# A change to a kernel

A Trainium2 kernel in raw Bass. Each change is traced through the code before it is run; then its result is given, and at the end why.

## The inputs

From the reference program:

~~~python
D_MODEL = 1024
BATCH = 1
SEQ = 512
DEPTH = 2
CHUNK = 64
D_RWKV = D_MODEL // 2
HEAD_SIZE = 64
N_HEADS = D_RWKV // HEAD_SIZE
D_DECAY_LORA = max(32, int(round(1.8 * D_MODEL ** 0.5 / 32)) * 32)
D_AAA_LORA = max(32, int(round(1.8 * D_MODEL ** 0.5 / 32)) * 32)
D_MV_LORA = max(32, int(round(0.7 * D_MODEL ** 0.5 / 32)) * 32)
D_GATE_LORA = max(32, int(round(0.6 * D_MODEL ** 0.8 / 32)) * 32)
D_POOL = D_MODEL // 2
POOL_WINDOWS = (2, 4, 8, 16)
N_POOL_GROUPS = len(POOL_WINDOWS)
POOL_GROUP = D_POOL // N_POOL_GROUPS
D_FF = ((8 * D_MODEL // 3 + 255) // 256) * 256
N_SHIFT = 3 * D_RWKV + D_DECAY_LORA + D_AAA_LORA + D_GATE_LORA
N_IN = N_SHIFT + D_POOL + 2 * D_MODEL
N_MOD = 6 * D_MODEL
EPS_RMS = 1e-6
EPS_GN = 64e-5
GRID_W = 64
PLE_DIM = 256
EPS = 1e-6
GLA_HEADS = 4
GLA_DK = 128
GLA_DV = 256
GLA_KEY = GLA_HEADS * GLA_DK
GLA_VAL = GLA_HEADS * GLA_DV
GLA_RANK = 16
GLA_TAU = 16.0
GLA_CHUNK = 64
ATTN_HEADS = 8
ATTN_KV_HEADS = 2
HEAD_DIM = 128
def setup_inputs(seed=0):
    out = dict(first_inputs(seed))
    for name, value in second_inputs(seed + 1).items():
        if name != "x":
            out[name + "_2"] = value
    return out
def setup_inputs(seed=0):
    import zlib
    import numpy as np
    out = dict(_drawn_inputs(seed))
    spreads = {}
    factors = {'mu_v': 2.956,
     'w_up': 4.793,
     'a0': 4.62,
     'v0': 5.582,
     'lnx_b': 8.0,
     'g_q_norm_2': 8.0,
     'g_k_norm_2': 8.0}
    for name, (base, spread) in spreads.items():
        noise = np.random.default_rng([zlib.crc32(name.encode()), seed]).standard_normal(out[name].shape)
        drawn = base * np.exp(spread * noise) if base else spread * noise
        out[name] = __import__('jax').numpy.asarray(drawn.astype(out[name].dtype))
    for name, factor in factors.items():
        out[name] = (out[name] * factor).astype(out[name].dtype)
    return out
~~~

## The kernel

This version passes the check below. Parts that the changes do not touch are left out, as marked.

~~~python
from contextlib import ExitStack
import numpy as np
import concourse.bass as bass
from concourse import mybir
F32 = mybir.dt.float32
F32R = mybir.dt.float32r
ALU = mybir.AluOpType
ACT = mybir.ActivationFunctionType
AX = mybir.AxisListType
P = 128
T = 512
NCH = T // P
D = 1024
DT = D // P
DEPTH = 2
SLAB = 16
D_R = 512
ZPAD = 8
RT = D_R // P
HEAD = 64
NH = D_R // HEAD
HID = 2816
HT = HID // P
HALF = HT // 2
# ... lines 25 to 30 left out
GDV = 256
# ... lines 32 to 34 left out
LEVELS = (1, 2, 4, 8, 16, 32, 64)
# ... lines 36 to 50 left out
NCOL = 2 * W1C + 8 + 2 * W2C
K_ID, K_ONES, K_HEADS, K_ROT, K_STRICT, K_INCL, K_INCLREV, K_LEVEL = 0, 1, 2, 3, 4, 5, 6, 7
# ... lines 53 to 55 left out
class Signals:
    def __init__(self, nc, ctx, known):
        self.nc, self.ctx, self.known = nc, ctx, known
        self.sems, self.count, self.at = {}, {}, {}
    def sem(self, name):
        if name not in self.sems:
            self.sems[name] = self.ctx.enter_context(self.nc.semaphore(name))
            self.count[name] = 0
        return self.sems[name]
    def passed(self, name, key=None, by=1):
        self.sem(name)
        self.count[name] += by
        if key is not None:
            self.at[(name, key)] = self.count[name]
# ... lines 70 to 76 stand in the diff
        place = [nc.sbuf_base + (-nc.sbuf_base) % 64]
        def fixed(name, shape, dt=F32):
            o = place[0]
            place[0] += (int(np.prod(shape[1:])) * 4 + 31) // 32 * 32
            return nc.alloc_sbuf_tensor_at(name, shape, dt, offset=o)
# ... lines 82 to 87 left out
        col = fixed("col", [P, NCOL])
        kst = fixed("kst", [P, NK, P])
        inv_cnt = fixed("inv_cnt", [P, 4, 16])
        sml = fixed("sml", [P, 4, 512])
# ... lines 92 to 102 stand in the diff
            o = arena + int(kb * 1024)
            assert o + int(np.prod(shape[1:])) * 4 <= nc.sbuf_usable_end, name
            return nc.alloc_sbuf_tensor_at(name, shape, dt, offset=o)
# ... lines 106 to 120 left out
        mt = [ar(f"mt{g}", 68 + 2 * g, [P, 4, P]) for g in range(2)]
        mi = [ar(f"mi{g}", 72 + 2 * g, [P, 4, P]) for g in range(2)]
        gm = [ar(f"gm{g}", 76 + 2 * g, [P, 4, P]) for g in range(2)]
# ... lines 124 to 137 left out
        yb_hi = ar("yb_hi", 16, [P, 4, T], F32R)
        yb_lo = ar("yb_lo", 24, [P, 4, T], F32R)
        mx_lo = ar("mx_lo", 0, [P, DT, T], F32R)
        mx_hi = ar("mx_hi", 68, [P, DT, T], F32R)
        ssq = ar("ssq", 86, [P, T])
        sqt = ar("sqt", 88, [P, T])
        diag = ar("diag", 90, [P, NCH, P])
        nt = ar("nt", 92, [P, T])
        sq_ = [ssq, sqt]
# ... lines 147 to 155 stand in the diff
        rope_t = ar("rope_t", 0, [P, 2, T])
# ... lines 157 to 176 left out
        gate_st2 = ar("gate_st2", 0, [P, T])
# ... lines 178 to 203 left out
        slabs = []
        slab_end = {}
        jobs = {}
# ... lines 207 to 213 stand in the diff
            kind, l, m = job
# ... lines 215 to 217 left out
        sem, count, passed = sig.sem, sig.value, sig.passed
        def done(job):
            pool, n, _, _ = jobs[job]
            return sem(f"{pool}_done"), n + 1
        def bank_of(job):
            return psum[jobs[job][2]]
        def bank_read(job):
            return sem(f"bank{jobs[job][2]}_read")
        def turn(job):
# ... lines 227 to 232 stand in the diff
            seen = set()
            def begin(name, pool):
                n = used[pool]
                first, banks = BANKS[pool]
                b, uses = first + n % banks, n // banks
                if uses:
                    pe.wait_ge(sem(f"bank{b}_read"), uses)
                else:
                    sem(f"bank{b}_read")
                used[pool] += 1
                jobs[name] = (pool, n, b, uses)
                return psum[b]
            def done_sem(name):
                return sem(f"{jobs[name][0]}_done")
            def close(name):
                closed[name] = len(closed)
                for s in touched:
                    slab_end[s] = done(name)
                touched.clear()
# ... lines 252 to 278 left out
            def group(members, ready):
                banks = [begin(name, "lin") for name, _, _, _ in members]
                for k in range(DT):
                    pe.wait_ge(sem(ready(k)[0]), count(*ready(k)))
                    seen.add(ready(k))
                    for (name, matrix, l, m), bank in zip(members, banks):
# ... lines 285 to 288 left out
                        if k == DT - 1:
                            ins.then_inc(done_sem(name), 1)
# ... lines 291 to 294 left out
            def fill(n):
                for at in range(side["at"], min(side["at"] + n, DT * len(side["jobs"]))):
# ... lines 297 to 305 left out
                    if k == DT - 1:
# ... lines 307 to 326 stand in the diff
                    pe.wait_ge(sem(ready[0]), count(*ready))
                pe.matmul(bank[:], kst[:, which, :], src, start=True, stop=True).then_inc(done_sem(name), 1)
                close(name)
# ... lines 330 to 355 left out
            def wkv_chunk(l, c):
# ... lines 357 to 385 left out
                for v in range(1, len(LEVELS)):
                    last = v == len(LEVELS) - 1
                    for g in range(2):
# ... lines 389 to 396 left out
                        ins.then_inc(done_sem(name), 1)
                        close(name)
                    for g in range(2):
# ... lines 400 to 402 left out
                        if not last:
# ... lines 404 to 418 stand in the diff
                name = ("w0", l, c)
                bank = begin(name, "aux")
# ... lines 421 to 429 left out
                ins.then_inc(done_sem(name), 1)
# ... lines 431 to 435 left out
                for g in range(2):
                    pe.wait_ge(*moved(("mamt", l, c, g, len(LEVELS) - 1)))
# ... lines 438 to 444 left out
                if c < NCH - 1:
# ... lines 446 to 452 left out
                    ins.then_inc(done_sem(name), 1)
# ... lines 454 to 463 left out
                ins.then_inc(done_sem(name), 1)
# ... lines 465 to 473 stand in the diff
                for d in range(RT):
                    for name, rows, ready in ((("zw", l, d), slice(0, 64), ("tanh_ready", l)),
# ... lines 476 to 478 left out
                        pe.matmul(bank[:], sml[rows, 0, d * P:(d + 1) * P], wa[rows, :],
                                            start=True, stop=True).then_inc(done_sem(name), 1)
                        close(name)
                    if l:
                        name = ("zv", l, d)
                        bank = begin(name, "aux")
                        pe.wait_ge(sem("ps_ready"), count("ps_ready", (l, M_GLV)))
# ... lines 486 to 503 stand in the diff
                side_jobs([(("p", l, M_POOL + d), "w_in", l, M_POOL + d) for d in range(4)]
                          + [((n, l, m), "w_in", l, m0 + m) for m in range(DT) for n, m0 in (("ga", M_GA), ("gb", M_GB))])
# ... lines 506 to 508 left out
                for d in range(RT):
# ... lines 510 to 517 left out
                    pe.matmul(bank[:], sml[0:32, 2, d * P:(d + 1) * P], gl_s[0:32, 1, :],
                                        start=False, stop=True).then_inc(done_sem(name), 1)
                    close(name)
                for d in range(4):
# ... lines 522 to 524 left out
                    pe.matmul(bank[:], sml[:, 3, d * P:(d + 1) * P], zp[:, d, 16:528],
                                        start=True, stop=True).then_inc(done_sem(name), 1)
                    close(name)
                fill(4 * DT * (2 * DT + 4))
                for m in range(DT):
                    projection(("pa", l, m), "proj_a", l, m, lambda i: ("split_ready", ("ya", l, i)),
                               kt=RT, hi=ya_hi, lo=ya_lo)
                    projection(("pb", l, m), "proj_b", l, m, lambda i: ("split_ready", ("yb", l, i)),
                               kt=4, hi=yb_hi, lo=yb_lo)
# ... lines 534 to 539 stand in the diff
                for f in range(2):
                    for m in range(HALF):
                        mm = f * HALF + m
                        if mm > 1:
# ... lines 544 to 552 stand in the diff
                                   kt=HALF, hi=hid_hi, lo=hid_lo, k0=f * HALF)
            for l in range(DEPTH):
                block1(l)
            norm_sum(("nf", 0))
            def token_major(name, l, matrix, m0):
# ... lines 558 to 560 left out
                for t in range(NCH):
# ... lines 562 to 570 left out
                    ins.then_inc(done_sem(name + (t,)), 1)
# ... lines 572 to 650 left out
            def block2(l):
# ... lines 652 to 728 left out
                for f in range(2):
                    for m in range(HALF):
                        mm = f * HALF + m
# ... lines 732 to 751 left out
        def _(act):
            af = act.activation
            def load_small(l, which):
                act.dma_start(sml[:], small[l + 2 * which]).then_inc(sem("small_in"), 16)
                passed("small_in", (("b1", "b2")[which], l), by=16)
# ... lines 757 to 763 stand in the diff
            act.wait_ge(sem("c_ready"), passed("c_ready", 0))
            load_small(0, 0)
            act.wait_ge(sem("eps_ready"), count("eps_ready", 0))
            def col1(l, name, i):
                o = l * W1C + C1[name] + i
                return col[:, o:o + 1]
# ... lines 770 to 806 left out
            def gates_before(job, stage):
                while stored[0] < len(side_order) and closed[side_order[stored[0]]] < closed[job]:
                    gate = side_order[stored[0]]
                    act.wait_ge(*done(gate))
                    if stored[0]:
                        act.wait_ge(sem("gate_out"), 16 * stored[0])
                    ins = af(stage[:], bank_of(gate)[:], ACT.Copy if gate[0] == "p" else ACT.Sigmoid)
                    ins.then_inc(bank_read(gate), 1)
                    act.wait_ge(bank_read(gate), turn(gate))
                    act.dma_start(spilled(gate), stage[:]).then_inc(sem("gate_out"), 16)
                    passed("gate_out", gate, by=16)
                    stored[0] += 1
# ... lines 819 to 829 left out
            def block1(l):
# ... lines 831 to 928 left out
                act.wait_ge(sem("split_ready"), count("split_ready", ("ya", l, RT - 1)))
                for d in range(4):
                    job = ("pool", l, d)
                    if d >= 2:
                        act.wait_ge(sem("split_ready"), count("split_ready", ("yb", l, d - 2)))
# ... lines 934 to 940 left out
                for m in range(DT):
                    if m >= 2:
                        act.wait_ge(sem("split_ready"), count("split_ready", ("mx", l, m - 2)))
# ... lines 944 to 949 stand in the diff
                for f in range(2):
                    for m in range(HALF):
                        mm = f * HALF + m
                        job = (tag + "g", l, mm)
                        if mm >= 2:
                            act.wait_ge(sem("split_ready"), count("split_ready", (hid, l, (mm - 2) // HALF, (mm - 2) % HALF)))
                        act.wait_ge(*done(job))
                        af(hs[mm % 2][:, 0, :], bank_of(job)[:], ACT.Silu).then_inc(bank_read(job), 1)
# ... lines 958 to 962 left out
            def gla_in(l, h):
# ... lines 964 to 976 left out
                if h >= 2:
                    act.wait_ge(sem("split_ready"), count("split_ready", ("go", l, 2 * (h - 2) + 1)))
                for j in range(2):
# ... lines 980 to 982 left out
                    af(sg[h % 2][:, j, :], bank_of(job)[:], ACT.Silu).then_inc(bank_read(job), 1)
                    act.wait_ge(bank_read(job), turn(job))
            def gla_decay(l, h):
                flat = lambda t: t[:].rearrange("p c t -> p (c t)")
# ... lines 987 to 995 left out
                for i in range(2):
# ... lines 997 to 1002 stand in the diff
                    af(la[i][:], ln[i][:], ACT.Exp, scale=s).then_inc(sem("scalar_step"), 1)
# ... lines 1004 to 1055 left out
                act.wait_ge(sem("split_ready"), count("split_ready", ("go", l, DT - 1)))
# ... lines 1057 to 1093 left out
                act.wait_ge(sem("split_ready"), count("split_ready", ("ao", l, DT - 1)))
# ... lines 1095 to 1105 left out
                        act.wait_ge(sem("split_ready"), count("split_ready", ("h2", l, (mm - 2) // HALF, (mm - 2) % HALF)))
# ... lines 1107 to 1134 left out
        def _(dve):
            tt, ts, stt = dve.tensor_tensor, dve.tensor_scalar, dve.scalar_tensor_tensor
# ... lines 1137 to 1142 left out
                    ins.then_inc(sem("vector_step"), 1)
                    dve.wait_ge(sem("vector_step"), passed("vector_step"))
            dve.wait_ge(sem("const_in"), 64)
            def col1(l, name, i, n=1):
                o = l * W1C + C1[name] + i
                return col[:, o:o + n]
# ... lines 1149 to 1152 left out
                dve.tensor_copy(hi, src).then_inc(sem("vector_step"), 1)
                dve.wait_ge(sem("vector_step"), passed("vector_step"))
                tt(lo, src, hi.bitcast(F32), ALU.subtract).then_inc(sem("split_ready"), 1)
                dve.wait_ge(sem("split_ready"), passed("split_ready", key))
            def square_sum(src, first, key=None):
                if first:
                    tt(ssq[:], src, src, ALU.mult).then_inc(sem("vector_step"), 1)
                    dve.wait_ge(sem("vector_step"), passed("vector_step"))
                else:
                    tt(sqt[:], src, src, ALU.mult).then_inc(sem("vector_step"), 1)
                    dve.wait_ge(sem("vector_step"), passed("vector_step"))
# ... lines 1164 to 1168 left out
                        ins.then_inc(sem("vector_step"), 1)
                        dve.wait_ge(sem("vector_step"), passed("vector_step"))
            def inv_root(job, buf):
                dve.wait_ge(*moved(job))
                dve.reciprocal(buf, buf).then_inc(sem("vector_step"), 1)
                dve.wait_ge(sem("vector_step"), passed("vector_step"))
            def spread_root(key):
                dve.wait_ge(*moved(("norm", key)))
                dve.reciprocal(root4[:], root4[:]).then_inc(sem("vector_step"), 1)
                dve.wait_ge(sem("vector_step"), passed("vector_step"))
# ... lines 1179 to 1183 left out
            def normed_inputs(key, scale_of, shift_of=None):
                job = ("rs", key)
                rs = spread_root(key)
                for i in range(DT + 1):
# ... lines 1188 to 1195 left out
                    if i:
# ... lines 1197 to 1199 left out
                        if shift_of:
                            ins = stt(in_lo[:, j, :], nts[j % 2][:], shift_of(j), hi, ALU.add, ALU.subtract)
                        else:
# ... lines 1203 to 1217 stand in the diff
                ins = stt(gsc[:, 0:8], mod[:, 8:16], 1.0, col1(l, "norm1_g", 0, 8), ALU.add, ALU.mult)
                ins.then_inc(sem("vector_step"), 1)
                dve.wait_ge(sem("vector_step"), passed("vector_step"))
                ts(omk[:, 0:4], col1(l, "k_a", 0, 4), -1.0, 1.0, ALU.mult, ALU.add).then_inc(sem("vector_step"), 1)
                dve.wait_ge(sem("vector_step"), passed("vector_step"))
                ts(omk[:, 4:8], col1(l, "lnx_g", 0, 4), -1.0, None, ALU.mult).then_inc(sem("vector_step"), 1)
                dve.wait_ge(sem("vector_step"), passed("vector_step"))
# ... lines 1225 to 1230 left out
                        ins.then_inc(sem("vector_step"), 1)
                        dve.wait_ge(sem("vector_step"), passed("vector_step"))
                normed_inputs(("n1", l), lambda i: gsc[:, i:i + 1], lambda i: mod[:, i:i + 1])
                def shift(m, n, dst):
                    dve.wait_ge(*moved(("p", l, m)))
                    z = zbuf[n % 2]
                    tt(dst, z[:, ZPAD - 1:ZPAD - 1 + T], z[:, ZPAD:ZPAD + T], ALU.subtract).then_inc(sem("vector_step"), 1)
                    dve.wait_ge(sem("vector_step"), passed("vector_step"))
                    stt(dst, dst, col1(l, "mu", m), z[:, ZPAD:ZPAD + T], ALU.mult, ALU.add).then_inc(sem("ps_ready"), 1)
                    dve.wait_ge(sem("ps_ready"), passed("ps_ready", (l, m)))
# ... lines 1241 to 1251 stand in the diff
                    ins = ts(qr[:, d, 0, :], k_f[:, d, :], col1(l, "k_k", d), None, ALU.mult)
                    ins.then_inc(sem("vector_step"), 1)
                    dve.wait_ge(sem("vector_step"), passed("vector_step"))
# ... lines 1255 to 1257 left out
                    ins.then_inc(sem("vector_step"), 1)
                    dve.wait_ge(sem("vector_step"), passed("vector_step"))
                    tt(k_f[:, d, :], k_f[:, d, :], nv[:], ALU.mult).then_inc(sem("vector_step"), 1)
                    dve.wait_ge(sem("vector_step"), passed("vector_step"))
                    for c in range(NCH):
                        cs = slice(c * P, (c + 1) * P)
                        dve.tensor_tensor_scan(lcum[:, d, cs], kst[:, K_ONES, :], sgw[:, d, cs], 0.0,
                                                  ALU.mult, ALU.add).then_inc(sem("vector_step"), 1)
                        dve.wait_ge(sem("vector_step"), passed("vector_step"))
                    lcd = lcum[:, d, :].rearrange("p (c t) -> p c t", c=NCH)
                    dve.tensor_copy(lmid[:, d, :], lcd[:, :, 63]).then_inc(sem("vector_step"), 1)
                    dve.wait_ge(sem("vector_step"), passed("vector_step"))
                    ins = tt(lcd, lcd, lmid[:, d, :].unsqueeze(2).to_broadcast([P, NCH, P]), ALU.subtract)
                    ins.then_inc(sem("vector_step"), 1)
                    dve.wait_ge(sem("vector_step"), passed("vector_step"))
# ... lines 1273 to 1279 stand in the diff
                dve.wait_ge(sem("vector_step"), passed("vector_step"))
                dve.memset(sscal[:, :, NCH - 1:NCH], 0.0).then_inc(sem("lcum_ready"), 1)
                dve.wait_ge(sem("lcum_ready"), passed("lcum_ready", l))
                for d in range(RT):
                    inv = tmp[:, d, :]
                    dve.wait_ge(*moved(("kk", l, d)))
                    ts(inv, inv, 1e-12, None, ALU.max).then_inc(sem("vector_step"), 1)
                    dve.wait_ge(sem("vector_step"), passed("vector_step"))
                    dve.reciprocal(inv, inv).then_inc(sem("vector_step"), 1)
                    dve.wait_ge(sem("vector_step"), passed("vector_step"))
                    tt(qr[:, d, 0, :], qr[:, d, 0, :], inv, ALU.mult).then_inc(sem("vector_step"), 1)
                    dve.wait_ge(sem("vector_step"), passed("vector_step"))
                    tt(b_f[:, d, :], b_f[:, d, :], qr[:, d, 0, :], ALU.mult).then_inc(sem("vector_step"), 1)
                    dve.wait_ge(sem("vector_step"), passed("vector_step"))
                    dve.wait_ge(sem("decay_ready"), count("decay_ready", (l, d)))
                    tt(qr[:, d, 0, :], qr[:, d, 0, :], sgw[:, d, :], ALU.mult).then_inc(sem("vector_step"), 1)
                    dve.wait_ge(sem("vector_step"), passed("vector_step"))
                    r = qr[:, d, 1, :]
                    shift(M_R + d, 7 + d, r)
                    stt(tmp[:, d, :], r, col1(l, "r_k", d), k_f[:, d, :], ALU.mult, ALU.mult).then_inc(sem("rk_ready"), 1)
# ... lines 1300 to 1306 stand in the diff
                    tt(k_f[:, d, :], k_f[:, d, :], lcum[:, d, :], ALU.mult).then_inc(sem("vector_step"), 1)
                    dve.wait_ge(sem("vector_step"), passed("vector_step"))
                    if l:
                        shift(M_V + d, 11 + d, nv[:])
                        tt(v_f[:, d, :], v_f[:, d, :], nv[:], ALU.subtract).then_inc(sem("vector_step"), 1)
                        dve.wait_ge(sem("vector_step"), passed("vector_step"))
                        tt(v_f[:, d, :], v_f[:, d, :], gate_v[:, d, :], ALU.mult).then_inc(sem("vector_step"), 1)
                        dve.wait_ge(sem("vector_step"), passed("vector_step"))
                        tt(v_f[:, d, :], v_f[:, d, :], nv[:], ALU.add).then_inc(sem("vector_step"), 1)
                        dve.wait_ge(sem("vector_step"), passed("vector_step"))
                    else:
                        shift(M_V + d, 11 + d, v_f[:, d, :])
                dve.memset(st[:], 0.0).then_inc(sem("wkv_in"), 1)
                dve.wait_ge(sem("wkv_in"), passed("wkv_in", l))
                for d in range(RT):
                    job = ("rk", l, d)
# ... lines 1323 to 1328 left out
                for d in range(RT):
# ... lines 1330 to 1332 left out
                    stt(y, bank_of(job)[:], 1.0 / HEAD, y, ALU.mult, ALU.subtract).then_inc(bank_read(job), 1)
# ... lines 1334 to 1337 left out
                    tt(y, y, yr[d % 2][:], ALU.mult).then_inc(sem("vector_step"), 1)
                    dve.wait_ge(sem("vector_step"), passed("vector_step"))
                    ins = ts(y, y, omk[:, 4 + d:5 + d], col1(l, "lnx_b", d), ALU.mult, ALU.add)
                    ins.then_inc(sem("vector_step"), 1)
                    dve.wait_ge(sem("vector_step"), passed("vector_step"))
                    tt(y, y, bonus[:, d, :], ALU.add).then_inc(sem("vector_step"), 1)
                    dve.wait_ge(sem("vector_step"), passed("vector_step"))
# ... lines 1345 to 1352 left out
                for m in range(DT):
# ... lines 1354 to 1359 left out
                    tt(mt_[0][:], mt_[0][:], mt_[1][:], ALU.add).then_inc(sem("vector_step"), 1)
                    dve.wait_ge(sem("vector_step"), passed("vector_step"))
# ... lines 1362 to 1369 left out
                ins = stt(gsc[:, 8:16], mod[:, 32:40], 1.0, col1(l, "norm2_g", 0, 8), ALU.add, ALU.mult)
                ins.then_inc(sem("vector_step"), 1)
                dve.wait_ge(sem("vector_step"), passed("vector_step"))
# ... lines 1373 to 1378 stand in the diff
                        dve.wait_ge(*moved(("fg", l, mm)))
                        job = ("fu", l, mm)
                        h = hs[mm % 2]
                        dve.wait_ge(*done(job))
                        tt(h[:, 1, :], h[:, 0, :], bank_of(job)[:], ALU.mult).then_inc(bank_read(job), 1)
# ... lines 1384 to 1391 stand in the diff
                        ins = stt(x[:, m, :], bank_of(job)[:], gate2[:, m:m + 1], x[:, m, :], ALU.mult, ALU.add)
# ... lines 1393 to 1397 left out
            def wkv_chunk(l, c):
                pair = kst[:, K_STRICT:K_INCL + 1, :]
# ... lines 1400 to 1410 left out
                            ins.then_inc(sem("vector_step"), 1)
                            dve.wait_ge(sem("vector_step"), passed("vector_step"))
                for g in range(2):
                    ins = tt(mt[g][:], units[:, 4 * g:4 * g + 4, 0, :], four(K_LEVEL), ALU.mult)
                    ins.then_inc(sem("vector_step"), 1)
                    dve.wait_ge(sem("vector_step"), passed("vector_step"))
                    tt(mt[g][:], four(K_ID), mt[g][:], ALU.subtract).then_inc(sem("mt_ready"), 1)
                    dve.wait_ge(sem("mt_ready"), passed("mt_ready", (l, c, g)))
                for v in range(1, len(LEVELS)):
# ... lines 1420 to 1423 left out
                    for g in range(2):
                        flat = lambda t: t[:].rearrange("p j t -> p (j t)")
                        if v < len(LEVELS) - 1:
                            job = ("mam", l, c, g, v)
# ... lines 1428 to 1439 stand in the diff
                    dve.wait_ge(*done(job))
# ... lines 1441 to 1451 left out
                            ins.then_inc(sem("vector_step"), 1)
                            dve.wait_ge(sem("vector_step"), passed("vector_step"))
# ... lines 1454 to 1458 left out
            def pool_windows(l):
                dve.wait_ge(*done(("y", l, NCH - 1)))
                dve.memset(zp[:, :, 0:16], 0.0).then_inc(sem("vector_step"), 1)
                dve.wait_ge(sem("vector_step"), passed("vector_step"))
                for i in range(2):
                    dve.memset(zs[i][:, 0:16], 0.0).then_inc(sem("vector_step"), 1)
                    dve.wait_ge(sem("vector_step"), passed("vector_step"))
                for d, win in enumerate(WINDOWS):
                    dve.wait_ge(sem("zp_in"), count("zp_in", (l, 3)))
                    src, span, n = zp[:, d, :], 1, 0
                    while span < win:
# ... lines 1470 to 1473 left out
                        src, span, n = dst, 2 * span, n + 1
# ... lines 1475 to 1540 left out
            def gla_core(l, h):
# ... lines 1542 to 1570 left out
                for n in range(NCH - 1):
# ... lines 1572 to 1574 left out
                    for i in range(2):
                        part = bank[:, i * GDV:(i + 1) * GDV]
                        c = n if i == 0 else NCH - 2 - n
                        src = part
                        if n:
# ... lines 1580 to 1586 left out
                            src = gs[i][:, n, :]
# ... lines 1588 to 1646 left out
            def block2(l):
# ... lines 1648 to 1708 left out
                for f in range(2):
                    for m in range(HALF):
                        mm = f * HALF + m
# ... lines 1712 to 1739 left out
        def _(pool):
            for s in range(len(slabs)):
# ... lines 1742 to 1747 left out
                pool.tensor_tensor(w_lo[j][:], raw[j][:], w_hi[j][:].bitcast(F32), ALU.subtract).then_inc(
# ... lines 1749 to 1772 stand in the diff
            for i in range(DT):
                sp.wait_ge(sem("x_done"), count("x_done", i))
                sp.dma_start(out[:, i, :], x[:, i, :]).then_inc(sem("out_stored"), 16)
            sp.wait_ge(sem("out_stored"), 16 * DT)
        return {**sig.at}, slabs
def constants():
# ... lines 1779 to 1796 left out
    rope = np.ascontiguousarray(np.stack([np.cos(full), np.sin(full)], 1).astype(f))
# ... lines 1798 to 1800 left out
def columns(vectors):
    parts = []
    for v in vectors:
        v = np.asarray(v).reshape(-1)
        parts.append(np.pad(v, (0, -v.size % P)).reshape(-1, P).T)
    return np.concatenate(parts, 1)
def kernel(**inputs):
# ... lines 1808 to 1810 left out
    mats, rope, cnt = constants()
    feature_major = lambda t: np.ascontiguousarray(t.T.reshape(-1, P, t.shape[0]).transpose(1, 0, 2))
    z = lambda *s: np.zeros(s, np.float32)
    cols, small = [], []
# ... lines 1815 to 1837 left out
    for l in range(DEPTH):
# ... lines 1839 to 1845 left out
        small.append(np.concatenate([up[:, None], feature_major(a["p_2"][l, 0]), z(P, 1, 512)], 1))
# ... lines 1847 to 1853 stand in the diff
        counts, slabs = emit(nc, known, *args)
        return nc, counts, slabs
    _, counts, slabs = build(None, 400)
    nc, _, slabs = build(counts, len(slabs))
    stream = np.zeros((len(slabs), P, SLAB, P), np.float32)
# ... lines 1859 to 1866 stand in the diff
    r = run_bass_kernel_spmd(nc, [arrays], core_ids=[0])
    got = r.results[0]["out"]
    return np.ascontiguousarray(got.transpose(2, 1, 0).reshape(1, T, D))
~~~

## The check

Each version is built for the chip and then run in the instruction-level simulator with its race detector on. The run must end, and the outputs must be finite and agree with the reference within bounds. A version can fail by a data race, a semaphore race, a deadlock, NaN or inf, wrong values, a read of memory that it has not written, or a refusal by the build. The simulator fills memory that was never written with NaN and refuses most reads of bytes that still belong to an earlier tile.

## Change 1, to the kernel above

~~~diff
--- before.py
+++ after.py
@@ -70,7 +70,7 @@
         return self.count[name]
     def value(self, name, key):
         return self.known[(name, key)] if self.known else 1
-def emit(nc, known, wstream, ada_slabs, xT, cT, cols, consts, rope, inv_count, small, out):
+def emit(nc, known, wstream, ada_slabs, xT, c_rows, cols, consts, rope, inv_count, small, out):
     with ExitStack() as ctx:
         sig = Signals(nc, ctx, known)
         psum = [ctx.enter_context(nc.psum_tensor(f"psum{i}", [P, 512], F32)) for i in range(8)]
@@ -92,11 +92,9 @@
         mod = fixed("mod", [P, 48])
         gsc = fixed("gsc", [P, 16])
         omk = fixed("omk", [P, 8])
-        c_act = fixed("c_act", [P, 8])
         gate2 = fixed("gate2", [P, 8])
         root4 = fixed("root4", [P, NCH])
         eps = fixed("eps", [P, 4])
-        ada_of = lambda mm: (2 * mm,) if mm < HT - 1 else (2 * mm, 2 * mm + 2, 2 * mm + 4)
         order1 = [M_WA, M_GL, M_GLV] + [m + d for m in (M_K, M_R, M_V) for d in range(RT)]
         arena = place[0]
         def ar(name, kb, shape, dt=F32):
@@ -147,9 +145,10 @@
         nts = [nt, sqt]
         gin = [[ar(f"gin{i}{j}", 40 + 4 * i + 2 * j, [P, T]) for j in range(2)] for i in range(2)]
         mt_ = [ar(f"mt_{i}", 48 + 2 * i, [P, T]) for i in range(2)]
-        ada_first = [ar(f"ada_first{i}", 8 * i, [P, SLAB, P]) for i in range(8)]
-        ada_0 = [ar(f"ada_0{i}", kb, [P, SLAB, P]) for i, kb in enumerate((32, 40, 82.25))]
-        ada_1 = [ar(f"ada_1{i}", kb, [P, SLAB, P]) for i, kb in enumerate((24, 72))]
+        c_act = ar("c_act", 82.25, [P, D])
+        ada_buf = {kb: ar(f"ada_at{kb}", kb, [P, 2, D]) for kb in (0, 8, 16, 24, 32, 40, 48, 56, 72)}
+        ada_order = ([(0, m, 8 * m) for m in range(8)] + [(0, 8 + m, (32, 40)[m % 2]) for m in range(16)]
+                     + [(1, m, (24, 72)[m % 2]) for m in range(24)])
         hid_hi = ar("hid_hi", 0, [P, HALF, T], F32R)
         hid_lo = ar("hid_lo", 40, [P, HALF, T], F32R)
         hs = [ar(f"hs{i}", 64 + 4 * i, [P, 2, T]) for i in range(2)]
@@ -207,7 +206,7 @@
         used = {"lin": 0, "bg": 0, "aux": 0}
         BANKS = {"lin": (0, 3), "bg": (3, 1), "aux": (4, 4)}
         closed = {}
-        ada_at = []
+        ada_issue = {}
         cursor = {"slab": None, "at": SLAB}
         spill = nc.dram_tensor("spill", (36 * DEPTH, P, T), F32).ap()
         def spilled(job):
@@ -227,6 +226,8 @@
             return jobs[job][3] + 1
         def moved(job):
             return bank_read(job), turn(job)
+        def half(t, b, second):
+            return t.rearrange("p (n s b) -> p n s b", s=2, b=b)[:, :, second, :]
         block = ctx.enter_context(nc.Block())
         @block.tensor
         def _(pe):
@@ -307,20 +308,6 @@
                         ins.then_inc(done_sem(name), 1)
                         close(name)
                     side["at"] = at + 1
-            def ada(l, m0, slots):
-                name = ("ada", l, m0)
-                n = len(ada_at)
-                buf = slots[(m0 // 2) % len(slots)]
-                ada_at.append((buf, l, m0, len(slabs)))
-                bank = begin(name, "lin")
-                pe.wait_ge(sem(f"ada_in{n % 8}"), 16 * (n // 8 + 1))
-                pe.wait_ge(sem("c_ready"), count("c_ready", 0))
-                for j in range(2):
-                    for k in range(DT):
-                        ins = pe.matmul(bank[:, j:j + 1], buf[:, DT * j + k, :], c_act[:, k:k + 1],
-                                        start=(k == 0), stop=(k == DT - 1))
-                ins.then_inc(done_sem(name), 1)
-                close(name)
             def ones_sum(name, src, which, ready=None):
                 bank = begin(name, "aux")
                 if ready:
@@ -404,15 +391,15 @@
                             name = ("mam", l, c, g, v)
                             bank = begin(name, "aux")
                             for j in range(4):
-                                ins = pe.matmul(bank[:, j * P:(j + 1) * P], mt[g][:, j, :], gm[g][:, j, :],
-                                                start=True, stop=True)
+                                ins = pe.matmul(half(bank[:, j * P:(j + 1) * P], LEVELS[v], 0), mt[g][:, j, :],
+                                                half(gm[g][:, j, :], LEVELS[v], 0), start=True, stop=True)
                             ins.then_inc(done_sem(name), 1)
                             close(name)
                         name = ("mamt", l, c, g, v)
                         bank = begin(name, "aux")
                         for j in range(4):
-                            ins = pe.matmul(bank[:, j * P:(j + 1) * P], gm[g][:, j, :], mt[g][:, j, :],
-                                            start=True, stop=True)
+                            ins = pe.matmul(half(bank[:, j * P:(j + 1) * P], LEVELS[v], 1), gm[g][:, j, :],
+                                            half(mt[g][:, j, :], LEVELS[v], 1), start=True, stop=True)
                         ins.then_inc(done_sem(name), 1)
                         close(name)
                 fill(1)
@@ -465,9 +452,6 @@
                 close(name)
             def block1(l):
                 h_in = lambda i: ("split_ready", ("n1", l, i))
-                if l == 0:
-                    for m in range(0, 16, 2):
-                        ada(0, m, ada_first)
                 norm_sum(("n1", l))
                 group([(("p", l, m), "w_in", l, m) for m in (M_WA, M_GL, M_GLV)], h_in)
                 pe.wait_ge(sem("small_in"), count("small_in", ("b1", l)))
@@ -486,18 +470,11 @@
                         pe.matmul(bank[:], sml[32:64, 2, d * P:(d + 1) * P], gl_s[32:64, 1, :],
                                             start=True, stop=True).then_inc(done_sem(name), 1)
                         close(name)
-                late = list(range(16, 48, 2)) if l == 0 else []
-                def modulation():
-                    for m in late[:2]:
-                        ada(0, m, ada_0)
-                    del late[:2]
                 for m in range(M_K, M_K + RT):
                     projection(("p", l, m), "w_in", l, m, h_in)
-                    modulation()
                 for d in range(RT):
                     ones_sum(("kk", l, d), tmp[:, d, :], K_HEADS, ("kksq_ready", (l, d)))
                     projection(("p", l, M_R + d), "w_in", l, M_R + d, h_in)
-                    modulation()
                 for d in range(RT):
                     projection(("p", l, M_V + d), "w_in", l, M_V + d, h_in)
                     ones_sum(("rk", l, d), tmp[:, d, :], K_HEADS, ("rk_ready", (l, d)))
@@ -534,6 +511,8 @@
                 for m in range(DT):
                     projection(("wo", l, m), "w_out", l, m, lambda i: ("split_ready", ("mx", l, i)),
                                hi=mx_hi, lo=mx_lo)
+                if l == 0:
+                    ada_issue[1] = len(slabs)
                 norm_sum(("n2", l))
                 h_in = lambda i: ("split_ready", ("n2", l, i))
                 group([(("fg", l, 0), "w_gu", l, 0), (("fu", l, 0), "w_gu", l, HT), (("fg", l, 1), "w_gu", l, 1)], h_in)
@@ -544,9 +523,6 @@
                             projection(("fg", l, mm), "w_gu", l, mm, h_in)
                         if mm:
                             projection(("fu", l, mm), "w_gu", l, HT + mm, h_in)
-                        if l == 0:
-                            for a in ada_of(mm):
-                                ada(1, a, ada_1)
                     for m in range(DT):
                         projection(("fd", l, f, m), "w_down", l, m,
                                    lambda i: ("split_ready", ("hid", l, f, i)),
@@ -757,7 +733,7 @@
             act.dma_start(col[:], cols).then_inc(sem("const_in"), 16)
             act.dma_start(kst[:], consts).then_inc(sem("const_in"), 16)
             act.dma_start(inv_cnt[:], inv_count).then_inc(sem("const_in"), 16)
-            act.dma_start(c_act[:], cT).then_inc(sem("const_in"), 16)
+            act.dma_start(c_act[:], c_rows).then_inc(sem("const_in"), 16)
             act.dma_start(x[:], xT).then_inc(sem("x_in"), 16)
             act.wait_ge(sem("const_in"), 64)
             af(c_act[:], c_act[:], ACT.Silu).then_inc(sem("c_ready"), 1)
@@ -944,6 +920,12 @@
                     gate_back(gin[m % 2][0][:], ("ga", l, m))
                     gate_back(gin[m % 2][1][:], ("gb", l, m))
                 norm_root(("n2", l))
+                if l == 0:
+                    act.wait_ge(*done(("wo", l, DT - 1)))
+                    act.dma_start(c_act[:], c_rows).then_inc(sem("c_in"), 16)
+                    act.wait_ge(sem("c_in"), 16)
+                    af(c_act[:], c_act[:], ACT.Silu).then_inc(sem("c_ready"), 1)
+                    act.wait_ge(sem("c_ready"), passed("c_ready", 1))
                 high_parts(("n2", l), lambda i: mod[:, 24 + i:25 + i])
                 ffn(l, "f", "hid")
             def ffn(l, tag, hid):
@@ -997,6 +979,7 @@
                     af(ln[i][:], ln[i][:], ACT.Ln, bias=eps[:, 2:3]).then_inc(sem("log_ready"), 1)
                     act.wait_ge(sem("log_ready"), passed("log_ready", (l, h, i)))
             def gla_core(l, h):
+                gates_before(("gkt", l, h, 0), gate_st2)
                 for i in range(2):
                     s = (1.0, -1.0)[i] / TAU
                     act.wait_ge(sem("cum_ready"), count("cum_ready", (l, h, i)))
@@ -1203,15 +1186,26 @@
                             ins = tt(in_lo[:, j, :], nts[j % 2][:], hi, ALU.subtract)
                         ins.then_inc(sem("split_ready"), 1)
                         dve.wait_ge(sem("split_ready"), passed("split_ready", key + (j,)))
-            def ada(l, m):
-                job = ("ada", l, m)
-                dve.wait_ge(*done(job))
-                tt(mod[:, m:m + 2], bank_of(job)[:, 0:2], col1(l, "ada_b", m, 2), ALU.add).then_inc(bank_read(job), 1)
-                dve.wait_ge(bank_read(job), turn(job))
+            ada_done = [0]
+            def ada(pairs):
+                for n in range(ada_done[0], ada_done[0] + pairs):
+                    l, pair, kb = ada_order[n]
+                    buf = ada_buf[kb]
+                    dve.wait_ge(sem(f"ada_in{n % 2}"), 16 * (n // 2 + 1))
+                    for j in range(2):
+                        m = 2 * pair + j
+                        ins = stt(buf[:, j, :], buf[:, j, :], 1.0, c_act[:], ALU.mult, ALU.mult,
+                                  accum_out=mod[:, m:m + 1])
+                        ins.then_inc(sem("ada_step"), 1)
+                        dve.wait_ge(sem("ada_step"), passed("ada_step", (n, j)))
+                    m = 2 * pair
+                    tt(mod[:, m:m + 2], mod[:, m:m + 2], col1(l, "ada_b", m, 2), ALU.add).then_inc(sem("vector_step"), 1)
+                    dve.wait_ge(sem("vector_step"), passed("vector_step"))
+                ada_done[0] += pairs
             def block1(l):
                 if l == 0:
-                    for m in range(0, 16, 2):
-                        ada(0, m)
+                    dve.wait_ge(sem("c_ready"), count("c_ready", 0))
+                    ada(8)
                     dve.wait_ge(sem("x_in"), 16)
                     for i in range(DT):
                         square_sum(x[:, i, :], i == 0, ("n1", 0) if i == DT - 1 else None)
@@ -1241,11 +1235,6 @@
                 shift(M_WA, 0, wa[:])
                 shift(M_GL, 1, gl_s[:, 0, :])
                 shift(M_GLV, 2, gl_s[:, 1, :])
-                late = list(range(16, 48, 2)) if l == 0 else []
-                def modulation():
-                    for m in late[:2]:
-                        ada(0, m)
-                    del late[:2]
                 for d in range(RT):
                     shift(M_K + d, 3 + d, k_f[:, d, :])
                     dve.wait_ge(*moved(("za", l, d)))
@@ -1273,7 +1262,8 @@
                     ins = tt(sgw[:, d, :], lcum[:, d, :], sgw[:, d, :], ALU.subtract)
                     ins.then_inc(sem("vector_step"), 1)
                     dve.wait_ge(sem("vector_step"), passed("vector_step"))
-                    modulation()
+                    if l == 0:
+                        ada(1)
                 lc = lcum[:].rearrange("p d (c t) -> p d c t", c=NCH)
                 ins = tt(sscal[:, :, 0:NCH - 1], lc[:, :, 0:NCH - 1, P - 1], lmid[:, :, 1:NCH], ALU.add)
                 ins.then_inc(sem("vector_step"), 1)
@@ -1300,7 +1290,8 @@
                     dve.wait_ge(sem("rk_ready"), passed("rk_ready", (l, d)))
                     tt(r, r, e_neg[d % 2][:], ALU.mult).then_inc(sem("r_ready"), 1)
                     dve.wait_ge(sem("r_ready"), passed("r_ready", (l, d)))
-                    modulation()
+                    if l == 0:
+                        ada(3)
                 for d in range(RT):
                     tt(b_f[:, d, :], b_f[:, d, :], lcum[:, d, :], ALU.mult).then_inc(sem("vector_step"), 1)
                     dve.wait_ge(sem("vector_step"), passed("vector_step"))
@@ -1373,6 +1364,8 @@
                 normed_inputs(("n2", l), lambda i: gsc[:, 8 + i:9 + i], lambda i: mod[:, 24 + i:25 + i])
                 dve.tensor_copy(gate2[:], mod[:, 40:48]).then_inc(sem("vector_step"), 1)
                 dve.wait_ge(sem("vector_step"), passed("vector_step"))
+                if l == 0:
+                    dve.wait_ge(sem("c_ready"), count("c_ready", 1))
                 for f in range(2):
                     for m in range(HALF):
                         mm = f * HALF + m
@@ -1384,8 +1377,7 @@
                         dve.wait_ge(bank_read(job), turn(job))
                         split(h[:, 1, :], hid_hi[:, m, :], hid_lo[:, m, :], ("hid", l, f, m))
                         if l == 0:
-                            for a in ada_of(mm):
-                                ada(1, a)
+                            ada(1 if mm < HT - 2 else 2)
                     for m in range(DT):
                         job = ("fd", l, f, m)
                         dve.wait_ge(*done(job))
@@ -1428,12 +1420,15 @@
                             dve.wait_ge(*done(job))
                             bank = bank_of(job)
                             dve.wait_ge(*moved(("inv_t", l, c, g)))
-                            tt(flat(mi[g]), flat(mi[g]), bank[:], ALU.subtract).then_inc(bank_read(job), 1)
+                            part = half(flat(mi[g]), LEVELS[v], 0)
+                            ins = tt(part, part, half(bank[:], LEVELS[v], 0), ALU.subtract)
+                            ins.then_inc(bank_read(job), 1)
                             dve.wait_ge(bank_read(job), turn(job))
                         job = ("mamt", l, c, g, v)
                         dve.wait_ge(*done(job))
                         bank = bank_of(job)
-                        tt(flat(mt[g]), flat(mt[g]), bank[:], ALU.subtract).then_inc(bank_read(job), 1)
+                        part = half(flat(mt[g]), LEVELS[v], 1)
+                        tt(part, part, half(bank[:], LEVELS[v], 1), ALU.subtract).then_inc(bank_read(job), 1)
                         dve.wait_ge(bank_read(job), turn(job))
                 if c < NCH - 1:
                     job = ("state", l, c)
@@ -1749,24 +1744,20 @@
                     sem("slab_split"), 1)
         @block.sync
         def _(sp):
-            def load_ada(e):
-                buf, l, m0, _ = ada_at[e]
-                src = ada_slabs[l, m0 // 2]
-                sp.dma_start(buf[:], src).then_inc(sem(f"ada_in{e % 8}"), 16)
-            for e in range(8):
-                load_ada(e)
-            e = 8
+            def load_ada(n):
+                l, pair, kb = ada_order[n]
+                before = [i for i in range(n) if ada_order[i][2] == kb]
+                if before:
+                    sp.wait_ge(sem("ada_step"), count("ada_step", (before[-1], 1)))
+                if l == 1 and n < 26:
+                    sp.wait_ge(*done(("wo", 0, DT - 1)))
+                sp.dma_start(ada_buf[kb][:], ada_slabs[l, pair]).then_inc(sem(f"ada_in{n % 2}"), 16)
+            ada_before = [0] * 8 + [2 + n // 4 for n in range(16)] + [ada_issue[1] + 2 + n for n in range(24)]
+            n = 0
             for s in range(len(slabs)):
-                while e < len(ada_at) and ada_at[e][3] + 2 <= s:
-                    if e == 8:
-                        sp.wait_ge(sem("split_ready"), count("split_ready", ("n1", 0, DT - 1)))
-                    elif e in (24, 25):
-                        sp.wait_ge(*done(("wo", 0, DT - 1)))
-                    else:
-                        _, l, m0, _ = ada_at[e - (5 if e < 11 else 3 if e < 24 else 2)]
-                        sp.wait_ge(*done(("ada", l, m0)))
-                    load_ada(e)
-                    e += 1
+                while n < len(ada_order) and ada_before[n] <= s:
+                    load_ada(n)
+                    n += 1
                 if s >= 2:
                     sp.wait_ge(sem("slab_split"), s - 1)
                 sp.dma_start(raw[s % 2][:], wstream[s]).then_inc(sem(f"slab_in{s % 2}"), 16)
@@ -1847,7 +1838,7 @@
     weights["w_in"], weights["w_in2"] = np.stack(w_in), np.stack(w_in2)
     def build(known, n_slabs):
         nc = bacc.Bacc("TRN2", target_bir_lowering=False, num_devices=1)
-        shapes = {"weight_slabs": (n_slabs, P, SLAB, P), "ada_slabs": (DEPTH, 24, P, SLAB, P), "x_in": (P, DT, T), "c_in": (P, DT), "cols": (P, NCOL),
+        shapes = {"weight_slabs": (n_slabs, P, SLAB, P), "ada_slabs": (DEPTH, 24, P, 2, D), "x_in": (P, DT, T), "c_in": (P, D), "cols": (P, NCOL),
                   "consts": (P, NK, P), "rope": (P, 2, T), "inv_count": (P, 4, 16), "small": (4, P, 4, 512)}
         args = [nc.dram_tensor(n, s, F32, kind="ExternalInput").ap() for n, s in shapes.items()]
         args.append(nc.dram_tensor("out", (P, DT, T), F32, kind="ExternalOutput").ap())
@@ -1859,8 +1850,8 @@
     for s, blocks in enumerate(slabs):
         for i, (name, l, k, m) in enumerate(blocks):
             stream[s, :, i] = weights[name][l, k * P:(k + 1) * P, m * P:(m + 1) * P]
-    ada = a["ada_w"].reshape(DEPTH, DT, P, 24, 2, P).transpose(0, 3, 2, 4, 1, 5).reshape(DEPTH, 24, P, SLAB, P)
-    arrays = {"weight_slabs": stream, "ada_slabs": ada, "x_in": feature_major(a["x"][0]), "c_in": columns([a["c"]]),
+    ada = a["ada_w"].reshape(DEPTH, D, 24, 2, P).transpose(0, 2, 4, 3, 1)
+    arrays = {"weight_slabs": stream, "ada_slabs": ada, "x_in": feature_major(a["x"][0]), "c_in": np.broadcast_to(a["c"], (P, D)),
               "cols": np.concatenate(cols, 1), "consts": mats, "rope": rope, "inv_count": cnt,
               "small": np.stack(small)}
     arrays = {k: np.ascontiguousarray(v, dtype=np.float32) for k, v in arrays.items()}
~~~

### Trace

1. The hunks, in order.
 - `emit` takes `c_rows`. The fixed `c_act` and `ada_of` go.
 - `c_act` moves to arena 82.25 KiB as [P, D]. `ada_buf` gives nine 8 KiB places, and `ada_order` gives 48 (layer, pair, place) entries.
 - `ada_issue` replaces `ada_at`, and `half` selects alternate column blocks.
 - PE: `ada` and all its calls go. The "mam"/"mamt" matmuls write half the columns. `ada_issue[1]` records a slab number.
 - ACT: `c_act` comes from `c_rows` and is reloaded after "wo" (`c_in`, `c_ready`). `gla_core` gains `gates_before`.
 - DVE: `ada(pairs)` is a product with `accum_out` into `mod`, signalled on `ada_step`. It is called with 8, then 1 per K head tile, 3 per R tile, and 1 or 2 per `mm`. The mi/mt updates use `half`.
 - SP: `load_ada` is rewritten, `ada_before` is new, and `ada_in` has two semaphores.
 - Host: the shapes of `ada_slabs` and `c_in`, and the arrays that fill them.

2. Host layout. `reshape(DEPTH, D, 24, 2, P).transpose(0, 2, 4, 3, 1)` gives [l, pair, p, j, D], the declared (DEPTH, 24, P, 2, D). The column is pair·256 + j·128 + p, so each partition holds its own weight row and `mod[:, 2*pair+j]` is the right destination. `c_in` is broadcast to (P, D). These agree.

3. The halved matmuls. For v=1, b=2, a 128-column block becomes 32 groups of 2×2, and `half` gives [P, 32, 2], 64 columns. For v=6, b=64, it gives [P, 1, 64]. DVE reads the same halves of the 512-column bank: 128 groups at b=2 and 4 at b=64, matching four j blocks. Is a PSUM column read that no matmul wrote? No: write and read use the same `LEVELS[v]` and the same `second`. That closes within the printed lines.

4. The new DVE operand. `stt(buf[:, j, :], buf[:, j, :], 1.0, c_act[:], ...)` has two SBUF inputs and an SBUF output, all full-partition starts at 0. The Trainium skill's page on VectorE warns of two SBUF inputs that start in different quadrants; here both start in the same one. The later `tt` on `mod` waits on `ada_step`, whose values run 1, 2, … in one engine's order.

5. Space at 82.25 KiB. `c_act` is 1024·4 = 4096 bytes, from 84224 to 88320 relative to the arena. `ssq` starts at 86·1024 = 88064. The two share 256 bytes: columns 960..1023 of `c_act` are columns 0..63 of `ssq`. Does `ssq` get written while `c_act` is needed? In `block1(0)`, `ada(8)` runs, then `square_sum(x[:, i, :], i == 0, ...)` writes all of `ssq`. Then `ada(1)` and `ada(3)` read `c_act` again for pairs 8..23, and no reload stands before them; the reload follows "wo". So on a chip mod columns 16..47 of layer 0 would be formed with 64 of 1024 multipliers replaced by sums of squares. Both accesses are DVE's and ordered by its waits, so this fault is not a race. It stands, if the run gets that far.

6. SP's loads, first trips. `ada_before` is eight zeros, then `2 + n // 4` for 16 entries: entries 8..11 at slab 2, 12..15 at slab 3, and so on. At s=0, entries 0..7 go to places 0..56 with no wait. Their `ada_in` waits run 16·(n//2+1) on two semaphores. Two DMAs in flight share one semaphore here, which the Trainium skill's DMA page warns about: partial completions of a later load can fill the count of an earlier one. That is a possible fault on top, depending on timing.

7. At s=2, before slab 2 is started, the `while` issues four loads.
 - n=8, place 32: `before` is [4], so it waits for `ada_step` of (4,1). `ada(8)` supplies it.
 - n=9, place 40: waits for (5,1), also supplied.
 - n=10, place 32: waits for (8,1).
 - n=11, place 40: waits for (9,1).

8. Who raises (8,1)? The first `ada(1)` in DVE's K loop, at d=0, after `shift(M_K + 0, ...)`. Slabs 0 and 1 hold 32 blocks. The group of M_WA, M_GL and M_GLV uses 3·8 = 24, and the M_K projection uses blocks 24..31. So d=0 can finish with slabs 0 and 1 only: "za" and its siblings take `sml`, and the "kk" sum is waited for only in the later loop. n=10 is released.

9. Who raises (9,1)? The `ada(1)` at d=1, which follows `shift(M_K + 1, 4, k_f[:, 1, :])`. That begins with `dve.wait_ge(*moved(("p", l, M_K+1)))`, which needs the projection of M_K+1: blocks 32..39, the start of slab 2. Could those blocks sit in an earlier slab? The stream starts in `block1(0)`, `SLAB` is 16, and the printed calls before it consume exactly 32 blocks. Any unseen extra projection would only push M_K+1 later.

10. The ring. SP stands at `sp.wait_ge(sem("ada_step"), count("ada_step", (9, 1)))` for n=11. The start of slab 2, `sp.dma_start(raw[s % 2][:], wstream[s])`, comes after it in the same stream. PE waits for slab 2 to form M_K+1, ACT waits for PE, DVE waits for ACT's move, and SP waits for DVE. The SP block is the only printed loader of `wstream`. The removed code loaded by `ada_at[e][3] + 2 <= s`, tied to the slab where PE used each buffer, and that tie is gone. Entry 13 at s=3 would meet the same ring: it waits for (11,1), which needs M_K+3 in blocks 48..55, slab 3.

11. Layer 1's loads. `ada_issue[1] + 2 + n` spaces one load per slab. n=24 and 25 wait for "wo", and later ones for the load two before. `ada` takes one pair per `mm`, with 20·1 + 2·2 = 24 pairs. Each `mm` uses 16 blocks, one slab, so the pace is plausible. The second `c_ready` is awaited by DVE before the loop. `gates_before` in `gla_core` writes `gate_st2` at arena 0; the lines that own those bytes then are left out, so nothing is held on it.

12. Weighing. The ring of step 10 depends on no timing: SP's fourth load at s=2 needs a result that needs slab 2. A stopped run yields no values to compare. The overlap of step 5 is a separate fault, and the shared `ada_in` counts are only a possible fault. The forecast is that the run halts early in layer 0, with SP, PE, ACT and DVE waiting in a circle.

Verdict before the run: it deadlocks (chance of passing: 3 in 100).

### Result

The version failed with a semaphore race.

~~~text
SemaphoreRace: DVE (I-22646) waits for semaphore $162 ada_in0 >= 16, which can be met by SP (I-30901) (incremented it to 16) and also by SP (I-30907) (incremented it to 64): on hardware the wait may pass after either.
~~~

## Why change 1 failed

Another version passed the same check. Against the failing version (the hunks that bear on the fault; 2 others are left out):

~~~diff
--- before.py
+++ after.py
@@ -137,17 +137,18 @@
         yb_lo = ar("yb_lo", 24, [P, 4, T], F32R)
         mx_lo = ar("mx_lo", 0, [P, DT, T], F32R)
         mx_hi = ar("mx_hi", 68, [P, DT, T], F32R)
-        ssq = ar("ssq", 86, [P, T])
-        sqt = ar("sqt", 88, [P, T])
-        diag = ar("diag", 90, [P, NCH, P])
-        nt = ar("nt", 92, [P, T])
+        ssq = ar("ssq", 86.25, [P, T])
+        sqt = ar("sqt", 88.25, [P, T])
+        diag = ar("diag", 90.25, [P, NCH, P])
+        nt = ar("nt", 92.25, [P, T])
         sq_ = [ssq, sqt]
         nts = [nt, sqt]
         gin = [[ar(f"gin{i}{j}", 40 + 4 * i + 2 * j, [P, T]) for j in range(2)] for i in range(2)]
         mt_ = [ar(f"mt_{i}", 48 + 2 * i, [P, T]) for i in range(2)]
         c_act = ar("c_act", 82.25, [P, D])
         ada_buf = {kb: ar(f"ada_at{kb}", kb, [P, 2, D]) for kb in (0, 8, 16, 24, 32, 40, 48, 56, 72)}
-        ada_order = ([(0, m, 8 * m) for m in range(8)] + [(0, 8 + m, (32, 40)[m % 2]) for m in range(16)]
+        ada_order = ([(0, m, 8 * m) for m in range(8)] + [(0, 8 + m, 32 if m in (0, 2, 4, 6, 8, 10, 12) else 40)
+                                                              for m in range(16)]
                      + [(1, m, (24, 72)[m % 2]) for m in range(24)])
         hid_hi = ar("hid_hi", 0, [P, HALF, T], F32R)
         hid_lo = ar("hid_lo", 40, [P, HALF, T], F32R)
@@ -1191,7 +1192,7 @@
                 for n in range(ada_done[0], ada_done[0] + pairs):
                     l, pair, kb = ada_order[n]
                     buf = ada_buf[kb]
-                    dve.wait_ge(sem(f"ada_in{n % 2}"), 16 * (n // 2 + 1))
+                    dve.wait_ge(sem(f"ada_in{n % 8}"), 16 * (n // 8 + 1))
                     for j in range(2):
                         m = 2 * pair + j
                         ins = stt(buf[:, j, :], buf[:, j, :], 1.0, c_act[:], ALU.mult, ALU.mult,
@@ -1263,7 +1264,7 @@
                     ins.then_inc(sem("vector_step"), 1)
                     dve.wait_ge(sem("vector_step"), passed("vector_step"))
                     if l == 0:
-                        ada(1)
+                        ada(1 if d else 2)
                 lc = lcum[:].rearrange("p d (c t) -> p d c t", c=NCH)
                 ins = tt(sscal[:, :, 0:NCH - 1], lc[:, :, 0:NCH - 1, P - 1], lmid[:, :, 1:NCH], ALU.add)
                 ins.then_inc(sem("vector_step"), 1)
@@ -1751,8 +1754,9 @@
                     sp.wait_ge(sem("ada_step"), count("ada_step", (before[-1], 1)))
                 if l == 1 and n < 26:
                     sp.wait_ge(*done(("wo", 0, DT - 1)))
-                sp.dma_start(ada_buf[kb][:], ada_slabs[l, pair]).then_inc(sem(f"ada_in{n % 2}"), 16)
-            ada_before = [0] * 8 + [2 + n // 4 for n in range(16)] + [ada_issue[1] + 2 + n for n in range(24)]
+                sp.dma_start(ada_buf[kb][:], ada_slabs[l, pair]).then_inc(sem(f"ada_in{n % 8}"), 16)
+            ada_before = [0] * 10 + [3, 3, 4, 4, 5, 5, 5, 6, 6, 6, 6, 7, 7, 8]
+            ada_before += [ada_issue[1] + 2 + n + (6 if n >= 12 else 0) for n in range(24)]
             n = 0
             for s in range(len(slabs)):
                 while n < len(ada_order) and ada_before[n] <= s:
~~~

The message follows from this line: `sp.dma_start(ada_buf[kb][:], ada_slabs[l, pair]).then_inc(sem(f"ada_in{n % 2}"), 16)`. `ada_before` begins with eight zeros, and places 0 to 56 have no earlier user, so SP starts entries 0 to 7 with no wait between them. Entries 0, 2, 4 and 6 all raise `ada_in0`, to 16, 32, 48 and 64.

DVE's first call, `ada(8)`, waits for `ada_in0` >= 16 for entry 0. The transfers are not ordered with each other, so the increment counted as 64, likely entry 6's, can also meet that wait. The message states the deciding rule: such a wait may pass after either.

In the repair, `ada_in{n % 8}` with `16 * (n // 8 + 1)` gives each of the first eight its own semaphore. Entries 8 and 9 reuse `ada_in0` and `ada_in1`, but start only after `ada_step` of (4,1) and (5,1). DVE has passed its waits on entries 0 and 1 by then. That cures the race for these loads.

A chip would be harmed too. The Trainium skill's DMA page says in-flight transfers sharing one semaphore can fill an earlier one's count before its data has landed, so `stt` could read incomplete weights.

The trace in hindsight. Step 6 quoted the sharing and the warning but called it "a possible fault on top, depending on timing". Step 12 then ranked it last. A race check asks which increments can meet a wait, so four unordered loads on `ada_in0` suffice. DVE waits there in `ada(8)`, before slab 2 matters, so this fault is also met before step 10's ring.

The ring itself still follows from the printed code, but it was not run. In the passing version entries 10 and 11 fall at slab 3, and `ada(1 if d else 2)` consumes entries 8 and 9 after M_K's first projection, which slabs 0 and 1 supply. That ring is gone.

Step 5's overlap also stands by arithmetic and was not run. With `ssq` at 86.25 it starts at 88320, exactly where `c_act` ends, so the passing version does not have it.

Step 11 was wrong to call the pace of layer 1's loads plausible. It left out the "fd" projections between the halves: 8·11 = 88 blocks, 5.5 slabs. The layer's fourteenth load, due at `ada_issue[1] + 15`, waits for the pair used at `mm` = 11, whose weights lie in a later slab. That is a second ring by the printed code, also not run; the passing version adds `(6 if n >= 12 else 0)`.

To carry over. When loads start together, list the increments that share each semaphore: if one that the consumer's wait does not count is ordered neither after that wait nor after the increments the wait counts, that wait is a certain race for the checker. Rank it by where the wait first stands, ahead of a hang that needs later progress.
